# A change to a kernel

A Trainium2 kernel in raw Bass. Each change is traced through the code before it is run; then its result is given, and at the end why.

## The inputs

From the reference program:

~~~python
D_MODEL = 1024
BATCH = 1
SEQ = 1024
DEPTH = 1
GLA_HEADS = 4
GLA_DK = 64
GLA_DV = 128
GLA_RANK = 16
GLA_TAU = 16.0
GLA_CHUNK = 64
SGU_GROUPS = 4
SGU_DC = 128
SGU_CHUNK = 128
D_FF = 4 * D_MODEL
EPS = 1e-6
GLA_QK = GLA_HEADS * GLA_DK
GLA_V = GLA_HEADS * GLA_DV
SGU_W = SGU_GROUPS * SGU_DC
D_MIX = GLA_V + SGU_W
IN_SIZES = (GLA_QK, GLA_QK, GLA_V, GLA_V, GLA_RANK, GLA_RANK, SGU_W, SGU_W)
D_IN = GLA_QK * 2 + GLA_V * 2 + GLA_RANK * 2 + SGU_W * 2
SPLIT_POINTS = (GLA_QK, 2 * GLA_QK, 2 * GLA_QK + GLA_V, 2 * GLA_QK + 2 * GLA_V,
                2 * GLA_QK + 2 * GLA_V + GLA_RANK, 2 * GLA_QK + 2 * GLA_V + 2 * GLA_RANK,
                2 * GLA_QK + 2 * GLA_V + 2 * GLA_RANK + SGU_W)
_first_inputs = first_inputs
_narrow_inputs = first_inputs
D_MIX_2 = 2 * D_MODEL
D_SSM = D_MIX_2 // 2
SSM_HEAD_DIM = 64
SSM_HEADS = D_SSM // SSM_HEAD_DIM
SSM_GROUPS = 2
SSM_HEADS_PER_GROUP = SSM_HEADS // SSM_GROUPS
D_STATE = 128
D_CONV = 5
CHUNK = 128
def setup_inputs(seed=0):
    out = dict(first_inputs(seed))
    for name, value in second_inputs(seed + 1).items():
        if name != "x":
            out[name + "_2"] = value
    for name, value in third_inputs(seed + 2).items():
        if name != "x":
            out[name + "_3"] = value
    return out
def setup_inputs(seed=0):
    import zlib
    import numpy as np
    out = dict(_drawn_inputs(seed))
    spreads = {}
    factors = {}
    for name, (base, spread) in spreads.items():
        noise = np.random.default_rng([zlib.crc32(name.encode()), seed]).standard_normal(out[name].shape)
        drawn = base * np.exp(spread * noise) if base else spread * noise
        out[name] = __import__('jax').numpy.asarray(drawn.astype(out[name].dtype))
    for name, factor in factors.items():
        out[name] = (out[name] * factor).astype(out[name].dtype)
    return out
~~~

## The kernel

This version passes the check below. Parts that the changes do not touch are left out, as marked.

~~~python
import math
from contextlib import ExitStack
from itertools import chain, islice
import numpy as np
import concourse.bass as bass
from concourse import mybir
F32 = mybir.dt.float32
F32R = mybir.dt.float32r
I32 = mybir.dt.int32
ALU = mybir.AluOpType
ACT = mybir.ActivationFunctionType
AX = mybir.AxisListType
ADD, SUB, MUL, MAX, MIN = ALU.add, ALU.subtract, ALU.mult, ALU.max, ALU.min
ALPHA = 2.0 ** 0.25
S = 1024
NT = 8
class Queue:
    def __init__(self, sem):
        self.sem, self.n, self.items = sem, 0, []
    def __call__(self, fn, *a, w=(), inc=True, **k):
        self.n += inc
        self.items.append((fn, a, k, list(w), self.sem if inc else None, 1))
        return (self.sem, self.n)
    def dma(self, fn, out, in_, sem, w=()):
        self.items.append((fn, (out, in_), {}, list(w), sem, 16))
    def later(self, fn):
        self.items.append((fn, None, None, [], None, 0))
    def now(self):
        return (self.sem, self.n)
    def emit(self, eng):
        seen = {}
        def wait(w):
            for sem, v in w:
                if v > 0 and seen.get(id(sem), 0) < v:
                    eng.wait_ge(sem, v)
                    seen[id(sem)] = v
# ... lines 37 to 45 left out
    def __init__(self, t):
        self.t, self._w, self.held = t, [], False
    @property
    def w(self):
        return self._w
    @w.setter
    def w(self, toks):
        self._w, self.held = toks, False
class Ring:
    def __init__(self, ts):
        self.s, self.i = [Slot(t) for t in ts], -1
    def get(self):
        for _ in self.s:
            self.i = (self.i + 1) % len(self.s)
            if not self.s[self.i].held:
                self.s[self.i].held = True
                return self.s[self.i]
        raise RuntimeError("no slot is free")
def weave(*parts):
    live = [[g, n, 0] for g, n in parts]
    while live:
        x = min(live, key=lambda x: (x[2] + 0.5) / x[1])
        x[2] += 1
        try:
            next(x[0])
        except StopIteration:
            live.remove(x)
def steps(g):
    for _ in g:
        pass
def bc(ap, shape):
    return ap.broadcast_to(shape)
def build(nc, A, out, upto=3, tap=None):
    ctx = ExitStack()
    with ctx:
        program(nc, A, out, ctx, upto, tap)
def program(nc, A, out, ctx, upto, tap):
    names = [0]
    def sbt(c, shape, dt=F32):
        names[0] += 1
        return c.enter_context(nc.sbuf_tensor(f"t{names[0]}", shape, dt))
    def sem(name):
        return ctx.enter_context(nc.semaphore(name))
    PE, AC, DV, PO = (Queue(sem(n)) for n in ("s_pe", "s_ac", "s_dv", "s_po"))
    SP = Queue(sem("s_sp"))
    T, V, G, C = nc.tensor, nc.vector, nc.gpsimd, nc.scalar
    dram = nc.dram_tensor
    YM = dram("ym_scratch", [2048, S], F32, kind="Internal").ap()
    XD = dram("x_scratch", [S, 1024], F32, kind="Internal").ap()
    ZG = dram("zg_scratch", [1024, S], F32, kind="Internal").ap()
    ZS = dram("zs_scratch", [8, 128, 1024], F32, kind="Internal").ap()
    GS = dram("gs_scratch", [16, 128, 1024], F32, kind="Internal").ap()
    YC = dram("yc_scratch", [1024, S], F32, kind="Internal").ap()
# ... lines 99 to 101 left out
    def dma(q, out_, in_, w=()):
        d = dsem[dcount[0] % len(dsem)]
        dcount[0] += 1
        before = [(d[0], d[1])] if d[1] else []
        d[1] += 16
        fn = {id(SP): nc.sync.dma_start, id(PO): G.dma_start, id(AC): C.dma_start}[id(q)]
        q.dma(fn, out_, in_, d[0], w=list(w) + before)
        return (d[0], d[1])
    HTh = sbt(ctx, [128, 8, S], F32R)
    HTl = sbt(ctx, [128, 8, S], F32R)
    WR = [sbt(ctx, [128, 2048]) for _ in range(2)]
    WH = [sbt(ctx, [128, 2048], F32R) for _ in range(2)]
    WL = [sbt(ctx, [128, 2048], F32R) for _ in range(2)]
# ... lines 115 to 119 left out
    PC = sbt(ctx, [128, 4 * 128])
    ss = sbt(ctx, [128, 64])
    st = sbt(ctx, [128, 64])
    PD = Ring([ctx.enter_context(nc.psum_tensor(f"pd{i}", [128, 512], F32)) for i in range(4)])
    PQt = [ctx.enter_context(nc.psum_tensor(f"pq{i}", [128, 1024], F32)) for i in range(2)]
    PB = Ring([PQt[0][:, 0:512], PQt[0][:, 512:1024], PQt[1][:, 0:512], PQt[1][:, 512:1024]])
    NR = 2
# ... lines 127 to 130 left out
    def load_unit(i):
        def go(wait):
            if i >= len(units):
                return
            if i >= NR:
                wait([(s_wh, i - NR + 1), (s_wl, i - NR + 1)])
            sz, pieces = units[i]
            for k, (o, src) in enumerate(pieces):
                ins = nc.sync.dma_start(o(WR[i % NR]), src)
                ins.then_inc(s_wr[i % NR], 16)
        SP.later(go)
    def need(i):
        return (s_wr[i % NR], sum(16 * len(units[j][1]) for j in range(i % NR, i + 1, NR)))
    def split_unit(i):
        def hi(wait):
            if i < len(units):
                wait([need(i)] + ([freed[i - 2]] if i >= 2 else []))
                n = units[i][0]
                C.activation(WH[i % 2][:, 0:n], WR[i % NR][:, 0:n], ACT.Copy).then_inc(s_wh, 1)
        def lo(wait):
            if i < len(units):
                wait([need(i), (s_wh, i + 1)])
                n = units[i][0]
                V.tensor_tensor(WL[i % 2][:, 0:n], WR[i % NR][:, 0:n],
                                  WH[i % 2][:, 0:n].bitcast(F32), SUB).then_inc(s_wl, 1)
        AC.later(hi)
        DV.later(lo)
    class Unit:
        def __init__(self, pieces, k, c):
# ... lines 160 to 172 left out
            self.w = [(s_wh, i + 1), (s_wl, i + 1)]
        def done(self):
            freed[self.i] = PE.now()
    def unit(W, parts, k0=0, k=8):
        c = sum(n for _, n in parts)
        pieces, o = [], 0
        for c0, n in parts:
            src = W[k0 * 128:(k0 + k) * 128, c0:c0 + n].rearrange("(k p) c -> p k c", p=128)
            def dst(t, o=o, n=n):
                return t[:, 0:k * c].rearrange("p (k c) -> p k c", k=k)[:, :, o:o + n]
            pieces.append((dst, src))
            o += n
        return Unit(pieces, k, c)
    def mms(out_, pairs, w, first=True, last=True, inc=True, start=None, by_k=()):
        n = len(pairs)
        tok = None
        for j, (l, r) in enumerate(pairs):
            s_ = (first and j == 0) if start is None else (start and j == 0)
            tok = PE(T.matmul, out_, l, r, start=s_, stop=(last and j == n - 1),
                     skip_group_check=True, inc=(inc and j == n - 1),
                     w=(list(w) if j == 0 else []) + (by_k[j // 3] if by_k and j % 3 == 0 else []))
        return tok
    def three(lh, ll, rh, rl):
        return [(lh, rh), (lh, rl), (ll, rh)]
    HT = Slot(None)
    HT.k = []
    def fm(u, m0, th, kk=8, w=()):
        b = PD.get()
        sl = slice(th * 512, th * 512 + 512)
        pairs = []
        for k in range(kk):
            pairs += three(u.h[:, k, m0:m0 + 128], u.l[:, k, m0:m0 + 128], HTh[:, k, sl], HTl[:, k, sl])
        t = mms(b.t[:, :], pairs, b.w + u.w + ([] if HT.k else HT.w) + list(w), by_k=HT.k)
        return b, t
    def tm(u, c0, n, tts, kk=8):
        b = PD.get()
        t = None
        for j, tt in enumerate(tts):
            sl = slice(tt * 128, tt * 128 + 128)
            pairs = []
            for k in range(kk):
                pairs += three(HTh[:, k, sl], HTl[:, k, sl], u.h[:, k, c0:c0 + n], u.l[:, k, c0:c0 + n])
            t = mms(b.t[:, j * n:(j + 1) * n], pairs, b.w + u.w + ([] if HT.k else HT.w),
                    inc=(j == len(tts) - 1), by_k=HT.k)
        return b, t
    def fence(extra=()):
        w = [q.now() for q in (PE, AC, DV, PO)] + list(extra) + [(d[0], d[1]) for d in dsem if d[1]]
        for q in (PE, AC, DV, PO, SP):
            q.later(lambda wait, w=w: wait(w))
# ... lines 222 to 228 left out
    CST = PO(G.affine_select, out=Linc[:, :], in_=ones[:, :], compare_op=ALU.is_ge, fill=0.0,
             base=0, pattern=[[-1, 128]], channel_multiplier=1)
    def rsqrt(dst, src, scale, eps, w):
        n = src.shape[-1]
        t = DV(V.tensor_scalar, dst, src, scale, eps, MUL, ADD, w=w)
        return PO(G.tensor_tensor, dst, dst, nhalf[:, 0:n], ALU.pow, w=[t])
    col = {}
    def columns(c, n0, parts):
        PR = sbt(c, [128, 128])
# ... lines 238 to 250 left out
    def vec(ap):
        return ap.rearrange("(k p) -> k p", p=128)
    def pc(name, i=0):
        c = col[name] + i
        return PC[:, c:c + 1]
    lam = sbt(ctx, [128, 4])
    ph = ExitStack()
# ... lines 258 to 289 left out
    def row_bcast(c, ap):
        n = ap.shape[-1]
        r = sbt(c, [128, n])
        return r, dma(SP, r[:, :], ap.partition_broadcast(128))
    def load_X(X, src):
        v = src.rearrange("(t p) d -> p t d", p=128)
        return [dma(SP, X[:, tt, :], v[:, tt, :]) for tt in range(NT)]
    def store_X(X, dst, w):
        v = dst.rearrange("(t p) d -> p t d", p=128)
        return [dma(SP, v[:, tt, :], X[:, tt, :], w=w[tt] if isinstance(w[0], list) else w) for tt in range(NT)]
    def split_HT(k, sl, src, scale, w):
        if scale is None:
            t1 = AC(C.activation, HTh[:, k, sl], src, ACT.Copy, w=w)
            t2 = DV(V.tensor_tensor, HTl[:, k, sl], src, HTh[:, k, sl].bitcast(F32), SUB, w=[t1] + w)
        else:
            t1 = AC(C.activation, HTh[:, k, sl], src, ACT.Copy, scale=scale, w=w)
            t2 = DV(V.scalar_tensor_tensor, HTl[:, k, sl], src, scale, HTh[:, k, sl].bitcast(F32), MUL, SUB,
                    w=[t1] + w)
        return t1, t2
    def squares(X, th, wt):
        a, b = PB.s[0], PB.s[1]
        for tt in range(th * 4, th * 4 + 4):
            t = AC(C.activation, PQt[0][:, :], X[:, tt, :], ACT.Square, accum_out=ss[:, 16 + tt:17 + tt],
                   w=list(wt[tt]) + a.w + b.w + [AC.now()])
        a.w, b.w = [t], [t]
        return t
    def rstd(th, t):
        sl = slice(16 + th * 4, 20 + th * 4)
        return rsqrt(st[:, sl], ss[:, sl], 1.0 / 1024, 1e-6, [t])
    def to_HT(srcs, th, ws, gname):
        for k in range(8):
            b = PD.get()
            for j in range(4):
                t = PE(T.transpose, b.t[:, j * 128:(j + 1) * 128], srcs[j][:, k * 128:(k + 1) * 128], ident[:, :],
                       w=b.w + [ws[j]], inc=(j == 3))
            t1, t2 = split_HT(k, slice(th * 512, th * 512 + 512), b.t[:, :], pc(gname, k) if gname else None, [t])
            b.w = [t1, t2]
            yield
        HT.w, HT.k = [t1, t2], []
# ... lines 329 to 331 left out
        sl, tok = [XN.get() for _ in range(8)], [None] * 8
        def scaled(tt, r):
            c = 16 + tt
            tok[tt] = DV(V.tensor_scalar, sl[tt].t[:, :], X[:, tt, :], st[:, c:c + 1], None, MUL,
                         w=[r] + list(wt[tt]) + sl[tt].w)
        for tt in range(4):
            scaled(tt, rs[0])
        r1 = rstd(1, tsq)
        for k, _ in enumerate(to_HT([x.t for x in sl[0:4]], 0, tok[0:4], gname)):
            if k % 2 == 1:
                scaled(4 + k // 2, r1)
        steps(to_HT([x.t for x in sl[4:8]], 1, tok[4:8], gname))
        for x in sl:
            x.w = [PE.now()]
    def rms_heads(O, n, d, sq, w, eps, name_scale=None):
        t = AC(C.activation, sq, O, ACT.Square, w=w)
        t = DV(V.tensor_reduce, ss[:, 0:n], sq, AX.X, ADD, w=[t])
        t = rsqrt(st[:, 0:n], ss[:, 0:n], 1.0 / d, eps, [t])
        return DV(V.tensor_tensor, O, O, bc(st[:, 0:n].unsqueeze(2), [128, n, d]), MUL, w=[t])
    def load_HT(got):
        reads = [PE.now()]
        HT.k = []
        for k, (s, td) in enumerate(got):
            t1 = AC(C.activation, HTh[:, k, :], s.t[:, :], ACT.Copy, w=[td] + reads)
            t2 = DV(V.tensor_tensor, HTl[:, k, :], s.t[:, :], HTh[:, k, :].bitcast(F32), SUB, w=[t1, td] + reads)
            s.w = [t1, t2]
            HT.k.append([t1, t2])
    def fetch(stage, src, w):
        got = []
        for k in range(8):
            s = stage.get()
            got.append((s, dma(AC, s.t[:, :], src[k * 128:(k + 1) * 128, :], w=s.w + w)))
        return got
    def add_proj(X, W, kg, xt, alpha=None):
# ... lines 366 to 382 left out
    ph = ExitStack()
    X = sbt(ph, [128, NT, 1024])
# ... lines 385 to 388 left out
    W = A["w_in"][0]
    ph = ExitStack()
# ... lines 391 to 393 left out
    qT, kT, bb = sbt(ph, [128, S]), sbt(ph, [128, S]), sbt(ph, [128, S])
    DE = sbt(ph, [128, 2, S])
    qin, kin, qx = sbt(ph, [128, S]), sbt(ph, [128, S]), sbt(ph, [128, S])
    vt = sbt(ph, [128, NT, 256])
# ... lines 398 to 400 left out
    O = sbt(ph, [128, NT, 2, 128])
# ... lines 402 to 418 left out
    for th in range(2):
# ... lines 420 to 428 left out
    def fm_store(u, m0, name, i, **how):
        s = stg.get()
        for th in range(2):
            b, t = fm(u, m0, th)
            t = AC(C.activation, s.t[:, th * 512:th * 512 + 512], b.t[:, :], w=[t] + s.w, **how)
            b.w = [t]
            if th == 1:
                gs_tok[name] = [dma(SP, GS[i], s.t[:, :], w=[t])]
                s.w = gs_tok[name]
            yield
# ... lines 439 to 478 left out
    def qk_first():
        u = unit(W, [(0, 128), (256, 128)])
        for th in range(2):
            sl = slice(th * 512, th * 512 + 512)
            b, t = fm(u, 0, th)
            qkv[0].append(AC(C.mul, qT[:, sl], b.t[:, :], 0.125, w=[t]))
            b.w = qkv[0][-1:]
            b, t = fm(u, 128, th)
            qkv[1].append(DV(V.tensor_copy, kT[:, sl], b.t[:, :], w=[t]))
            b.w = qkv[1][-1:]
        u.done()
    def v_first():
        u = unit(W, [(512, 256)])
        for t4 in range(4):
            b, t = tm(u, 0, 256, [2 * t4, 2 * t4 + 1])
            qkv[2].append(AC(C.copy, vt[:, 2 * t4:2 * t4 + 2, :], b.t[:, :].rearrange("p (a c) -> p a c", a=2),
                             w=[t]))
            b.w = qkv[2][-1:]
            yield
        u.done()
    def gla(pt, d, tq, tk, tv):
        D, E = DE[:, 0, :], DE[:, 1, :]
        for th in range(2):
# ... lines 502 to 523 left out
        t2 = AC(C.activation, E, D, ACT.Exp, scale=-1.0, w=[t])
# ... lines 525 to 533 left out
        for th in range(2):
# ... lines 535 to 639 left out
    ph = ExitStack()
# ... lines 641 to 649 left out
    VS = Ring([sbt(ph, [128, NT, 2, 128]) for _ in range(2)])
    UT = Ring([sbt(ph, [128, 2, S]) for _ in range(2)])
# ... lines 652 to 678 left out
    ph = ExitStack()
    X = sbt(ph, [128, NT, 1024])
# ... lines 681 to 694 left out
    eg, t2 = row_bcast(ph2, A["ln_emb_g_2"])
# ... lines 696 to 719 left out
        for tt in range(NT):
# ... lines 721 to 739 left out
    def ln_stats(X, th, wt):
        mv = st[:, 32:48]
        for tt in range(th * 4, th * 4 + 4):
            t1 = DV(V.bn_stats, ss[:, 0:6], X[:, tt, 0:512], w=list(wt[tt]) + [DV.now()])
            t2 = DV(V.bn_stats, ss[:, 6:12], X[:, tt, 512:1024])
            t3 = DV(V.bn_aggr, mv[:, 2 * tt:2 * tt + 2], ss[:, 0:12], w=[t2])
        var = mv.rearrange("p (t c) -> p t c", c=2)
        sl = slice(th * 4, th * 4 + 4)
        t = DV(V.tensor_scalar, st[:, sl], var[:, sl, 1], 1.0, 1e-5, MUL, ADD, w=[t3])
        return PO(G.tensor_tensor, st[:, sl], st[:, sl], nhalf[:, 0:4], ALU.pow, w=[t])
    def ln_apply(X, gr, br, th, w):
        mv = st[:, 32:48]
        toks = []
        for tt in range(th * 4, th * 4 + 4):
            t1 = DV(V.tensor_scalar, X[:, tt, :], X[:, tt, :], mv[:, 2 * tt:2 * tt + 1], st[:, tt:tt + 1],
                    SUB, MUL, w=w)
            t2 = DV(V.tensor_tensor, X[:, tt, :], X[:, tt, :], gr[:, :], MUL, w=[t1])
            toks.append(PO(G.tensor_tensor, X[:, tt, :], X[:, tt, :], br[:, :], ADD, w=[t2]))
        return toks
    def layernorm(X, gr, br, wt, w):
        a, b = ln_stats(X, 0, wt), ln_stats(X, 1, wt)
        return ln_apply(X, gr, br, 0, [a] + w) + ln_apply(X, gr, br, 1, [b] + w)
    def rms_scale(X, th, r, g, w):
        return [[DV(V.scalar_tensor_tensor, X[:, tt, :], X[:, tt, :], st[:, 16 + tt:17 + tt], g[:, :], MUL, MUL,
                    w=[r] + w)] for tt in range(th * 4, th * 4 + 4)]
# ... lines 765 to 776 left out
    for th in range(2):
# ... lines 778 to 781 left out
    W = A["w_in_2"][0]
    ph = ExitStack()
# ... lines 784 to 792 left out
    XS = [sbt(ph, [128, NT, 256]) for _ in range(2)]
    BC = [[sbt(ph, [128, S]), sbt(ph, [128, S]), sbt(ph, [128, NT, 128])] for _ in range(2)]
    y = sbt(ph, [128, NT, 512])
    PR = [sbt(ph, [128, S + 4])]
# ... lines 797 to 813 left out
    def hv(x):
        return x.rearrange("p (h d) -> p h d", h=4)
    small = []
    flat = (lambda x: x[:, :, :].rearrange("p a b -> p (a b)"))
    def ssm_steps():
# ... lines 819 to 837 left out
        mms(bvv[:, :, 16:32], [(Linc[:, :], dA[:, :, 16:32])], (), inc=False)
        t = mms(b.t[:, 256:512], [(ones[:, :], flat(dA))], ())
        t1 = DV(V.tensor_copy, acs[:, :, :], bvv, w=[t])
        yield
        t1 = DV(V.tensor_tensor, flat(wd), b.t[:, 256:512], flat(acs), SUB, w=[t1])
        t2 = AC(C.activation, flat(dcy), b.t[:, 256:512], ACT.Exp, w=[t1])
        b.w = [t2, t1]
# ... lines 845 to 848 left out
    def ssm_dense(i):
        g, half = i // 2, i % 2
        xs, (BT, CT, Bt) = XS[i % 2], BC[g]
        w0 = gone.get(i - 2, [])
        for n in ([1, 0] if half == 0 else [0]):
            if n == 0:
                u = unit(W, [(1024 + i * 256, 256)])
                ms = [2 * i, 2 * i + 1]
            else:
                u = unit(W, [(2048 + g * 128, 128), (2304 + g * 128, 128)])
                ms = [8 + g, 10 + g]
            for mi, m in enumerate(ms):
                p = Pad.get()
                for th in range(2):
                    b, t = fm(u, mi * 128, th)
                    tp = AC(C.copy, p.t[:, 2 + th * 512:2 + th * 512 + 512], b.t[:, :], w=[t, pz] + p.w)
                    b.w = [tp]
                    yield
# ... lines 867 to 873 left out
                p.w = [t]
                dst = a.t if m < 8 else (BT if m == 8 + g else CT)
                t = AC(C.activation, dst[:, :], a.t[:, :], ACT.Silu, w=[t] + w0)
                tB.setdefault(g, []).append(t)
                last = t
                if m != 10 + g:
                    for th in range(2):
                        b = PB.get()
                        for j in range(4):
                            tt = th * 4 + j
                            last = PE(T.transpose, b.t[:, j * 128:(j + 1) * 128], dst[:, tt * 128:(tt + 1) * 128],
                                      ident[:, :], w=b.w + [t], inc=(j == 3))
                        o = xs[:, th * 4:th * 4 + 4, (m % 2) * 128:(m % 2) * 128 + 128] if m < 8 else \
                            Bt[:, th * 4:th * 4 + 4, :]
                        t2 = AC(C.copy, o, b.t[:, :].rearrange("p (a c) -> p a c", a=4), w=[last] + w0)
                        b.w = [t2]
                        (tX.setdefault(i, []) if m < 8 else tB[g]).append(t2)
                        yield
                a.w = [last]
            u.done()
    def ssm_skip(i):
        g, half = i // 2, i % 2
        xs = XS[i % 2]
        for tt in range(NT):
            ytok[tt] = PO(G.tensor_tensor, hv(y[:, tt, half * 256:half * 256 + 256]), hv(xs[:, tt, :]),
                          bc(Dr[:, i * 4:i * 4 + 4].unsqueeze(2), h4), MUL, w=tX[i] + [ct[4]] + gone.get("y", []))
    def ssm_scan(i, d):
        g, half = i // 2, i % 2
        xs, (BT, CT, Bt) = XS[i % 2], BC[g]
        S_ = St[d]
        tri, strict = (Uinc, Lst) if d == 0 else (Linc, Ust)
        h0 = d * 16 + i * 4
        hs = slice(h0, h0 + 4)
        order = list(range(8)) if d == 0 else list(range(7, -1, -1))
        ts, tz = None, gone.get("s%d" % d)
        def scaled(tt):
            e = Er.get()
            for j in range(4):
                te = AC(C.mul, e.t[:, j, :], strict[:, :], dA[:, tt, h0 + j:h0 + j + 1], w=small + e.w + [tstr])
            return tt, e, te
        def front(tt, e, te):
            sl = slice(tt * 128, tt * 128 + 128)
            b = PB.get()
            t = mms(b.t[:, 0:128], [(BT[:, sl], CT[:, sl])], b.w + tB[g])
            cb = Cb.get()
            tcb = DV(V.tensor_tensor, cb.t[:, :], b.t[:, 0:128], tri[:, :], MUL, w=[t] + cb.w)
            b.w = [tcb]
            b = PB.get()
            for j in range(4):
                t = mms(b.t[:, j * 128:(j + 1) * 128], [(e.t[:, j, :], tri[:, :])], b.w + [te], inc=(j == 3))
            te = AC(C.activation, e.t[:, :, :], b.t[:, :].rearrange("p (a c) -> p a c", a=4), ACT.Exp, w=[t])
            b.w = [te]
            return tt, cb, tcb, e, te
        pend = front(*scaled(order[0]))
        yield
        for n, tt in enumerate(order):
            _, cb, tcb, e, te = pend
            sl = slice(tt * 128, tt * 128 + 128)
            Y = PD.get()
            if n > 0:
                t = mms(Y.t[:, 256:512], [(CT[:, sl], S_[:, :])], Y.w + [ts] + tB[g], inc=False)
            if n < 7:
                xw = Xw.get()
                txw = PO(G.tensor_tensor, hv(xw.t[:, :]), hv(xs[:, tt, :]), bc(wd[:, tt, hs].unsqueeze(2), h4),
                         MUL, w=tX[i] + small + xw.w)
            for j in range(4):
                tg = DV(V.scalar_tensor_tensor, e.t[:, j, :], e.t[:, j, :], dt_[:, tt, h0 + j:h0 + j + 1],
                        cb.t[:, :], MUL, MUL, w=[te, tcb])
            cb.w = [tg]
            if n < 7:
# ... lines 944 to 948 left out
            for j in range(4):
                t = mms(Y.t[:, j * 64:j * 64 + 64], [(e.t[:, j, :], xs[:, tt, j * 64:j * 64 + 64])],
                        Y.w + [tg] + tX[i], inc=(j == 3))
            tz = [t]
# ... lines 953 to 966 left out
            if n < 7:
                b = PB.get()
                t = mms(b.t[:, 0:256], [(Bt[:, tt, :], xw.t[:, :])], b.w + [txw] + tB[g])
                xw.w = [t]
                if n == 0:
# ... lines 972 to 978 left out
    def ssm_gate(i):
        u = unit(W, [(i * 256, 256)])
        for n in range(2):
            a = Acc.get()
            for th in range(2):
# ... lines 984 to 990 left out
                yield
        u.done()
    def ssm_fetch(i):
        for n in range(2):
            a = Acc.get()
            tz_[i, n] = a, dma(SP, a.t[:, :], ZS[i * 2 + n], w=a.w + [tz_[i, n]])
    def ssm_mul(i):
        half = i % 2
        for n in range(2):
            a, td = tz_[i, n]
            o = y[:, 4 * n:4 * n + 4, half * 256:(half + 1) * 256]
            t = DV(V.tensor_tensor, o, o, a.t[:, :].rearrange("p (a c) -> p a c", a=4), MUL,
                   w=[td] + [ytok[4 * n + j] for j in range(4)])
            for j in range(4):
                ytok[4 * n + j] = t
            a.w = [t]
    def ssm_out(g):
        for tt in range(8):
            tr = Tr.get()
            t = AC(C.activation, tr.t[:, :], y[:, tt, :], ACT.Square, accum_out=ss[:, tt:tt + 1],
                   w=[ytok[tt]] + tr.w)
            tr.w = [t]
        t = rsqrt(st[:, 0:8], ss[:, 0:8], 1.0 / 512, 1e-5, [t])
        t = DV(V.tensor_tensor, y[:, :, :], y[:, :, :], bc(st[:, 0:8].unsqueeze(2), [128, 8, 512]), MUL, w=[t])
        for m in range(4):
            a = Acc.get()
            for th in range(2):
                b = PB.get()
                for j in range(4):
                    t_ = PE(T.transpose, b.t[:, j * 128:(j + 1) * 128], y[:, th * 4 + j, m * 128:(m + 1) * 128],
                            ident[:, :], w=b.w + [t], inc=(j == 3))
                ty = AC(C.mul, a.t[:, th * 512:th * 512 + 512], b.t[:, :], pc("ssm_g", g * 4 + m), w=[t_] + a.w)
                b.w = [ty]
            r = (g * 4 + m) * 128
            ysp.append(dma(SP, YM[r:r + 128, :], a.t[:, :], w=[ty]))
            a.w = [ysp[-1]]
            yield
        gone["y"] = [PE.now()]
    def ssm_side(i):
        if i != 1:
            yield from ssm_gate(i)
        if i < 3:
            yield from ssm_dense(i + 1)
        if i == 0:
            yield from ssm_gate(1)
        ssm_fetch(i)
    weave((ssm_steps(), 30), (ssm_dense(0), 30))
    for i in range(4):
        ssm_skip(i)
        parts = [(ssm_scan(i, 0), 33), (ssm_scan(i, 1), 33)]
        parts.append((ssm_side(i), [24, 26, 20, 4][i]))
        weave(*parts)
        ssm_mul(i)
        gone[i] = [PE.now(), DV.now(), PO.now()]
        if i % 2 == 1:
            steps(ssm_out(i // 2))
            gone[i] = [PE.now(), DV.now(), PO.now()]
    fence()
    ph.close()
    ph = ExitStack()
    WD = 1920
    bias = sbt(ph, [128, WD])
    HB = [[sbt(ph, [128, S]) for _ in range(3)] + [sbt(ph, [128, NT, 128])] for _ in range(2)]
    vT = sbt(ph, [128, S])
    SR = Ring([sbt(ph, [128, 2, S]) for _ in range(3)])
    WT = Ring([sbt(ph, [128, 8, 512])])
    tmp = Ring([sbt(ph, [128, 512]) for _ in range(2)])
    sm = Ring([sbt(ph, [128, 8]) for _ in range(4)])
    o128 = sbt(ph, [128, 128])
    epsc = sbt(ph, [128, 1])
    to128 = DV(V.memset, o128[:, :], 1.0 / 128)
    teps = DV(V.memset, epsc[:, :], 1e-5)
    PQ = [Slot(PQt[0]), Slot(PQt[1])]
    t = PO(G.iota, bias[:, :], pattern=[[-1, WD]], base=896, channel_multiplier=1,
           allow_small_or_imprecise_dtypes=True)
    tbias = [AC(C.activation, bias[:, :], bias[:, :], ACT.Abs, w=[t])]
    tD, hgone = {}, {}
    def att_dense(h):
        qT, kT, gT, vt = HB[h % 2]
        w0 = hgone.get(h - 2, [])
        u = unit(W, [(2592 + h * 128, 128), (3616 + h * 128, 128)])
        tD[h] = []
        for m, dst in enumerate((qT, kT)):
            for th in range(2):
                b, t = fm(u, m * 128, th)
                t = AC(C.copy, dst[:, th * 512:th * 512 + 512], b.t[:, :], w=[t] + w0)
                b.w = [t]
                tD[h].append(t)
                yield
        u.done()
        u = unit(W, [(4640 + h * 128, 128), (5664 + h * 128, 128)])
        for th in range(2):
            b, t = fm(u, 0, th)
            t = AC(C.copy, vT[:, th * 512:th * 512 + 512], b.t[:, :], w=[t] + hgone.get("vT", []))
            b.w = [t]
            yield
        for th in range(2):
            b = PD.get()
            for j in range(4):
                tt = th * 4 + j
                t_ = PE(T.transpose, b.t[:, j * 128:(j + 1) * 128], vT[:, tt * 128:(tt + 1) * 128],
                        ident[:, :], w=b.w + [t], inc=(j == 3))
            t2 = AC(C.copy, vt[:, th * 4:th * 4 + 4, :], b.t[:, :].rearrange("p (a c) -> p a c", a=4), w=[t_] + w0)
            b.w = [t2]
            tD[h].append(t2)
            yield
        hgone["vT"] = [t_]
        for th in range(2):
            b, t = fm(u, 128, th)
            t = AC(C.activation, gT[:, th * 512:th * 512 + 512], b.t[:, :], ACT.Silu, w=[t] + w0)
            b.w = [t]
            tD[h].append(t)
            yield
        u.done()
    def att(h):
        qT, kT, gT, vt = HB[h % 2]
        tbias[0] = AC(C.mul, bias[:, :], bias[:, :], -4.0 if h == 0 else 0.5, w=[tbias[0], DV.now()])
        tb = tbias[0]
        def scores(tt):
            s, x = SR.get(), sm.get()
            qk = []
            for sh in range(2):
                for r in range(2):
                    rows = slice(64 * r, 64 * r + 64)
                    qk.append(mms(PQ[r].t[:, sh * 512:sh * 512 + 512],
                                  [(qT[rows, tt * 128:tt * 128 + 128], kT[rows, sh * 512:sh * 512 + 512])],
                                  PQ[r].w + tD[h]))
            for r in range(2):
                t = DV(V.tensor_tensor_reduce, out=s.t[:, r, :], in0=PQ[r].t[:, :],
                       in1=bias[:, 896 - 128 * tt:896 - 128 * tt + 1024], scale=0.125, scalar=-3.0e38,
                       op0=ADD, op1=MAX, accum_out=x.t[:, r:r + 1], w=[qk[2 + r], tb] + s.w + x.w)
                PQ[r].w = [t]
            t = DV(V.tensor_scalar, x.t[:, 2:4], x.t[:, 0:2], -1.0, None, MUL, w=[t])
            for r in range(2):
                t2 = AC(C.activation, s.t[:, r, :], s.t[:, r, :], ACT.Exp, bias=x.t[:, 2 + r:3 + r],
                        accum_out=x.t[:, 4 + r:5 + r], w=[t])
            return tt, s, x, t2
        def mixed(tt, s, x, t2):
            t = DV(V.reciprocal, x.t[:, 6:8], x.t[:, 4:6], w=[t2])
            t0 = AC(C.mul, s.t[:, 0, :], s.t[:, 0, :], x.t[:, 6:7], w=[t])
            t = DV(V.tensor_tensor, x.t[:, 5:6], x.t[:, 7:8], lam[:, 3:4], MUL, w=[t])
            t = DV(V.scalar_tensor_tensor, s.t[:, 0, :], s.t[:, 1, :], x.t[:, 5:6], s.t[:, 0, :], MUL, ADD,
                   w=[t, t0])
            x.w = [t]
            return t
        wt, wtoks = None, []
        pend = [scores(0)]
        yield
        pend.append(scores(1))
        yield
        for tt in range(NT):
            if tt % 4 == 0:
                wt, wtoks = WT.get(), []
            _, s, x, t2 = pend[0]
            t = mixed(*pend.pop(0))
            yield
            if tt < 6:
                pend.append(scores(tt + 2))
            yield
            for q2 in range(2):
                b = PD.get()
                for j in range(4):
                    t_ = PE(T.transpose, b.t[:, j * 128:(j + 1) * 128],
                            s.t[:, 0, (q2 * 4 + j) * 128:(q2 * 4 + j + 1) * 128], ident[:, :], w=b.w + [t],
                            inc=(j == 3))
                o = wt.t[:, q2 * 4:q2 * 4 + 4, (tt % 4) * 128:(tt % 4) * 128 + 128]
                i_ = b.t[:, :].rearrange("p (a c) -> p a c", a=4)
                if q2 == 0:
                    t2 = AC(C.copy, o, i_, w=[t_] + wt.w)
                else:
                    t2 = DV(V.tensor_copy, o, i_, w=[t_] + wt.w)
                b.w = [t2]
                wtoks.append(t2)
            s.w = [t_]
            yield
            if tt % 4 == 3:
                th = tt // 4
                sl = slice(th * 512, th * 512 + 512)
                b = PD.get()
                t_ = mms(b.t[:, :], [(vt[:, j, :], wt.t[:, j, :]) for j in range(8)], b.w + wtoks + tD[h])
                wt.w = [t_]
                o, q = tmp.get(), tmp.get()
                t1 = AC(C.copy, o.t[:, :], b.t[:, :], w=[t_] + o.w)
                t2 = AC(C.activation, q.t[:, :], b.t[:, :], ACT.Square, w=[t_] + q.w)
                b.w = [t2]
                b = PD.get()
                t2 = mms(b.t[:, :], [(o128[:, :], q.t[:, :])], b.w + [t2, to128])
                t2 = AC(C.activation, q.t[:, :], b.t[:, :], ACT.Ln, bias=epsc[:, 0:1], w=[t2, teps])
                b.w = [t2]
                t2 = AC(C.activation, q.t[:, :], q.t[:, :], ACT.Exp, scale=-0.5, w=[t2])
                gs = gT[:, sl]
                t1 = DV(V.scalar_tensor_tensor, gs, o.t[:, :], pc("subln"), gs, MUL, MUL, w=[t1] + tD[h])
                ty = DV(V.tensor_tensor, gs, gs, q.t[:, :], MUL, w=[t1, t2])
                o.w, q.w = [t1], [ty]
                r = (8 + h) * 128
                ysp.append(dma(SP, YM[r:r + 128, sl], gs, w=[ty]))
                yield
        hgone[h] = [PE.now(), DV.now()] + ysp[-2:]
    steps(att_dense(0))
    for h in range(8):
        if h < 7:
            weave((att(h), 27), (att_dense(h + 1), 10))
        else:
            steps(att(h))
    fence()
    ph.close()
    ph = ExitStack()
    X = sbt(ph, [128, NT, 1024])
    phs = ExitStack()
    stage = Ring([sbt(phs, [128, S]) for _ in range(8)])
    load_HT(fetch(stage, YM[0:1024, :], ysp))
    xt = load_X(X, XD)
    gr, t1 = row_bcast(phs, A["ln_g_2"][0])
    br, t2 = row_bcast(phs, A["ln_b_2"][0])
    got = fetch(stage, YM[1024:2048, :], ysp)
    add_proj(X, A["w_out_2"][0], 0, xt, ALPHA)
    load_HT(got)
    wt = add_proj(X, A["w_out_2"][0], 1, xt)
    toks = layernorm(X, gr, br, wt, [t1, t2])
    if upto == 2:
        stx = store_X(X, out[0], [[x] for x in toks])
        phs.close()
        ph.close()
        finish(nc, ctx, PE, AC, DV, PO, SP, stx)
        return
    stx = store_X(X, XD, [[x] for x in toks])
    norm_HT(X, stage, [[x] for x in toks], "g3")
    fence()
    phs.close()
    ph.close()
    W = A["w_in_3"][0]
    ph = ExitStack()
    PR = [sbt(ph, [128, S + 30]) for _ in range(2)]
    for p in PR:
        pz = PO(G.memset, p[:, 0:30], 0.0)
    Pad = Ring(PR)
    Acc = Ring([sbt(ph, [128, S]) for _ in range(2)])
    Sg_ = Ring([sbt(ph, [128, S]) for _ in range(6)])
    o128 = sbt(ph, [128, 128])
    to128 = DV(V.memset, o128[:, :], 1.0 / 128)
    eps = sbt(ph, [128, 1])
    teps = DV(V.memset, eps[:, :], 1e-6)
    ycs = []
    def taps(k, g):
        return pc("cw3a", 8 * k + g) if k < 16 else pc("cw3b", 8 * (k - 16) + g)
    cin, cacc = {}, {}
    def conv_dense(g):
        u = unit(W, [(g * 128, 128), (1024 + g * 128, 128)])
        p, sg = Pad.get(), Sg_.get()
        for th in range(2):
            sl = slice(th * 512, th * 512 + 512)
            b1, t1 = fm(u, 128, th)
            t1 = AC(C.activation, sg.t[:, sl], b1.t[:, :], ACT.Sigmoid, w=[t1] + sg.w)
            b1.w = [t1]
            yield
            b2, t2 = fm(u, 0, th)
            tp = DV(V.tensor_tensor, p.t[:, 30 + th * 512:30 + th * 512 + 512], b2.t[:, :], sg.t[:, sl], MUL,
                    w=[t2, t1, pz] + p.w)
            b2.w = [tp]
            yield
        u.done()
        sg.w = [tp]
        cin[g] = (p, tp)
    def conv_light(g):
        p, tp = cin[g]
        a = Acc.get()
        t = AC(C.activation, a.t[:, :], p.t[:, 0:S], ACT.Identity, scale=taps(0, g), bias=pc("cb3", g),
               w=[tp] + a.w)
        for k in range(1, 31):
            t = DV(V.scalar_tensor_tensor, a.t[:, :], p.t[:, k:k + S], taps(k, g), a.t[:, :], MUL, ADD, w=[t])
            yield
        p.w = [t]
        cacc[g] = (a, t)
    def conv_tail(g):
# ... lines 1265 to 1267 left out
        for th in range(2):
            sl = slice(th * 512, th * 512 + 512)
            b = PB.get()
            t1 = mms(b.t[:, :], [(o128[:, :], a.t[:, sl])], b.w + [t, to128])
            t1 = DV(V.tensor_tensor, a.t[:, sl], a.t[:, sl], b.t[:, :], SUB, w=[t1])
            b.w = [t1]
            yield
            t2 = AC(C.activation, sg.t[:, sl], a.t[:, sl], ACT.Square, w=[t1] + sg.w)
            b = PB.get()
            t2 = mms(b.t[:, :], [(o128[:, :], sg.t[:, sl])], b.w + [t2])
            t2 = AC(C.activation, sg.t[:, sl], b.t[:, :], ACT.Ln, bias=eps[:, 0:1], w=[t2, teps])
            b.w = [t2]
# ... lines 1280 to 1289 left out
    def gate_dense(n):
        u = unit(W, [(2048 + n * 256, 256)])
        for m in range(2):
            sg = Sg_.get()
            for th in range(2):
                b, t = fm(u, m * 128, th)
                t = AC(C.activation, sg.t[:, th * 512:th * 512 + 512], b.t[:, :], ACT.Silu, w=[t] + sg.w)
                b.w = [t]
# ... lines 1298 to 1300 left out
            sg.w = [zgs[-1]]
        u.done()
    def conv_side(g):
        if g % 2 == 1:
            yield from gate_dense(g // 2)
        if g < 7:
            yield from conv_dense(g + 1)
    steps(conv_dense(0))
    for g in range(8):
        parts = [(conv_light(g), 31), (conv_side(g), 8 if g % 2 else 4)]
        if g > 0:
            parts.append((conv_tail(g - 1), 11))
        weave(*parts)
    steps(conv_tail(7))
    fence()
    ph.close()
    ph = ExitStack()
# ... lines 1318 to 1323 left out
    LV = [64, 32, 16, 8, 4, 2, 1]
    tm_ = []
    for l, w_ in enumerate(LV):
        nb = 64 // w_
        mfv = Mf[:, :].rearrange("p (b h t) -> p b h t", b=nb, h=2)
# ... lines 1329 to 1338 left out
    t = DV(V.tensor_tensor, lb1[:, :], l0, l1, MAX)
    t = DV(V.tensor_tensor, lb[:, :], l0, lb1[:, :], SUB, w=[t])
    t = DV(V.tensor_tensor, lb1[:, :], l1, lb1[:, :], SUB, w=[t])
    t = AC(C.activation, lb[:, :], lb[:, :], ACT.Exp, w=[t])
    t = AC(C.activation, lb1[:, :], lb1[:, :], ACT.Exp, w=[t])
# ... lines 1344 to 1347 left out
    HB = [[sbt(ph, [128, S]) for _ in range(4)] + [sbt(ph, [128, NT, 128])] for _ in range(2)]
    vT = sbt(ph, [128, S])
    Dr_ = Ring([sbt(ph, [128, S]) for _ in range(3)])
    Zr = Ring([sbt(ph, [128, S]) for _ in range(3)])
    At = sbt(ph, [128, NT, 128])
    tAz = PO(G.memset, At[:, :, :], 0.0)
    kdt = sbt(ph, [128, NT, 128])
    O = sbt(ph, [128, NT, 128])
    Sr = Ring([sbt(ph, [128, 128]) for _ in range(2)])
    dec = sbt(ph, [128, 8])
    yh = []
    tD, hgone = {}, {}
    def rec_dense(h):
        qT, kT, bT, gT, vt = HB[h % 2]
        w0 = hgone.get(h - 2, [])
        tD[h] = []
        u = unit(W, [(4096 + h * 128, 128), (3072 + h * 128, 128)])
        for th in range(2):
            sl = slice(th * 512, th * 512 + 512)
            b, t = fm(u, 0, th)
            tf = AC(C.activation, bT[:, sl], b.t[:, :], ACT.Sigmoid, w=[t] + w0)
            tk = AC(C.activation, kT[:, sl], b.t[:, :], ACT.Sigmoid, scale=-1.0, w=[t] + w0)
            b.w = [tk]
            yield
        for th in range(2):
            b, t = fm(u, 128, th)
            tq = AC(C.activation, qT[:, th * 512:th * 512 + 512], b.t[:, :], ACT.Silu, w=[t] + w0)
            b.w = [tq]
            yield
        u.done()
        u = unit(W, [(5120 + h * 128, 128), (6144 + h * 128, 128)])
        for th in range(2):
            b, t = fm(u, 128, th)
            tq = AC(C.activation, gT[:, th * 512:th * 512 + 512], b.t[:, :], ACT.Silu, w=[t] + w0)
            b.w = [tq]
            yield
        for th in range(2):
            b, t = fm(u, 0, th)
            t = AC(C.copy, vT[:, th * 512:th * 512 + 512], b.t[:, :], w=[t] + hgone.get("vT", []))
            b.w = [t]
            yield
        u.done()
        for th in range(2):
            b = PD.get()
            for j in range(4):
                tt = th * 4 + j
                t_ = PE(T.transpose, b.t[:, j * 128:(j + 1) * 128], vT[:, tt * 128:(tt + 1) * 128],
                        ident[:, :], w=b.w + [t], inc=(j == 3))
            tv = AC(C.copy, vt[:, th * 4:th * 4 + 4, :], b.t[:, :].rearrange("p (a c) -> p a c", a=4),
                    w=[t_] + w0)
            b.w = [tv]
            yield
        hgone["vT"] = [t_]
        tD[h] = [tv]
    def rec(h):
        q, k, bb, gT, v = HB[h % 2]
        q, k, bb = q[:, :], k[:, :], bb[:, :]
        td = tD[h]
        ow = hgone.get(h - 1, [])
        t = DV(V.tensor_scalar, bb, bb, lb1[:, h:h + 1], lb[:, h:h + 1], MUL, ADD, w=td + [tlb])
# ... lines 1408 to 1411 left out
        tb = DV(V.tensor_tensor_scan, bb, M128[:, :], dd.t[:, :], 0.0, op0=MUL, op1=ADD, w=[t, tM])
# ... lines 1413 to 1421 left out
            def v4(x):
                return x.rearrange("p (b h t) -> p b h t", h=2, t=w_)
# ... lines 1424 to 1466 left out
        for th in range(2):
# ... lines 1468 to 1477 left out
        for th in range(2):
# ... lines 1479 to 1510 left out
        hgone[h] = [t]
# ... lines 1512 to 1515 left out
        for th in range(2):
# ... lines 1517 to 1527 left out
        hgone[h] = [PE.now(), AC.now(), DV.now(), PO.now()] + yh[-1:]
# ... lines 1529 to 1536 left out
    ph = ExitStack()
    X = sbt(ph, [128, NT, 1024])
# ... lines 1539 to 1570 left out
        for th in range(2):
# ... lines 1572 to 1618 left out
    def _(e):
        SP.emit(e)
    @block.tensor
    def _(e):
        PE.emit(e)
    @block.vector
    def _(e):
        DV.emit(e)
    @block.scalar
    def _(e):
        AC.emit(e)
    @block.gpsimd
    def _(e):
        PO.emit(e)
_INS = [
# ... lines 1634 to 1640 left out
def kernel(**inputs):
# ... lines 1642 to 1647 left out
    for name in _INS:
        a = _np.ascontiguousarray(inputs[name])
        arrays[f"in_{name}_dram"] = a
        args[name] = nc.dram_tensor(f"in_{name}_dram", a.shape, _mybir.dt.from_np(a.dtype),
                                    kind="ExternalInput").ap()
    o = nc.dram_tensor("out_0_dram", (1, 1024, 1024), F32, kind="ExternalOutput").ap()
# ... lines 1654 to 1657 left out
~~~

## The check

Each version is built for the chip and then run in the instruction-level simulator with its race detector on. The run must end, and the outputs must be finite and agree with the reference within bounds. A version can fail by a data race, a semaphore race, a deadlock, NaN or inf, wrong values, a read of memory that it has not written, or a refusal by the build. The simulator fills memory that was never written with NaN and refuses most reads of bytes that still belong to an earlier tile.

## Change 1, to the kernel above

~~~diff
--- before.py
+++ after.py
@@ -1050,8 +1050,10 @@
     ph = ExitStack()
     WD = 1920
     bias = sbt(ph, [128, WD])
-    HB = [[sbt(ph, [128, S]) for _ in range(3)] + [sbt(ph, [128, NT, 128])] for _ in range(2)]
-    vT = sbt(ph, [128, S])
+    QS = [sbt(ph, [128, S], F32R) for _ in range(2)]
+    KS = [sbt(ph, [128, S], F32R) for _ in range(2)]
+    KL = sbt(ph, [128, S], F32R)
+    HB = [[sbt(ph, [128, S]), sbt(ph, [128, NT, 128])] for _ in range(2)]
     SR = Ring([sbt(ph, [128, 2, S]) for _ in range(3)])
     WT = Ring([sbt(ph, [128, 8, 512])])
     tmp = Ring([sbt(ph, [128, 512]) for _ in range(2)])
@@ -1064,37 +1066,27 @@
     t = PO(G.iota, bias[:, :], pattern=[[-1, WD]], base=896, channel_multiplier=1,
            allow_small_or_imprecise_dtypes=True)
     tbias = [AC(C.activation, bias[:, :], bias[:, :], ACT.Abs, w=[t])]
-    tD, hgone = {}, {}
-    def att_dense(h):
-        qT, kT, gT, vt = HB[h % 2]
+    tD, tQ, scored, hgone = {}, {}, {}, {}
+    LO, HI = slice(0, 64), slice(64, 128)
+    def att_vg(h):
+        gT, vt = HB[h % 2]
         w0 = hgone.get(h - 2, [])
-        u = unit(W, [(2592 + h * 128, 128), (3616 + h * 128, 128)])
         tD[h] = []
-        for m, dst in enumerate((qT, kT)):
-            for th in range(2):
-                b, t = fm(u, m * 128, th)
-                t = AC(C.copy, dst[:, th * 512:th * 512 + 512], b.t[:, :], w=[t] + w0)
-                b.w = [t]
-                tD[h].append(t)
-                yield
-        u.done()
         u = unit(W, [(4640 + h * 128, 128), (5664 + h * 128, 128)])
         for th in range(2):
             b, t = fm(u, 0, th)
-            t = AC(C.copy, vT[:, th * 512:th * 512 + 512], b.t[:, :], w=[t] + hgone.get("vT", []))
+            vT = tmp.get()
+            t = AC(C.copy, vT.t[:, :], b.t[:, :], w=[t] + vT.w)
             b.w = [t]
             yield
-        for th in range(2):
             b = PD.get()
             for j in range(4):
-                tt = th * 4 + j
-                t_ = PE(T.transpose, b.t[:, j * 128:(j + 1) * 128], vT[:, tt * 128:(tt + 1) * 128],
+                t_ = PE(T.transpose, b.t[:, j * 128:(j + 1) * 128], vT.t[:, j * 128:(j + 1) * 128],
                         ident[:, :], w=b.w + [t], inc=(j == 3))
             t2 = AC(C.copy, vt[:, th * 4:th * 4 + 4, :], b.t[:, :].rearrange("p (a c) -> p a c", a=4), w=[t_] + w0)
-            b.w = [t2]
+            b.w, vT.w = [t2], [t_]
             tD[h].append(t2)
             yield
-        hgone["vT"] = [t_]
         for th in range(2):
             b, t = fm(u, 128, th)
             t = AC(C.activation, gT[:, th * 512:th * 512 + 512], b.t[:, :], ACT.Silu, w=[t] + w0)
@@ -1102,8 +1094,31 @@
             tD[h].append(t)
             yield
         u.done()
+    def att_qk(h):
+        tQ[h] = []
+        u = unit(W, [(2592 + h * 128, 128), (3616 + h * 128, 128)])
+        for m in range(2):
+            for th in range(2):
+                sl = slice(th * 512, th * 512 + 512)
+                b, t = fm(u, m * 128, th)
+                w = [t] + (scored[h - 1] if h else [])
+                D = QS if m == 0 else KS
+                AC(C.copy, D[0][LO, sl], b.t[LO, :], w=w)
+                ta = AC(C.copy, D[1][HI, sl], b.t[HI, :])
+                if m == 0:
+                    L0, L1 = D[0][HI, sl], D[1][LO, sl]
+                else:
+                    AC(C.copy, D[0][HI, sl], b.t[LO, :])
+                    ta = AC(C.copy, D[1][LO, sl], b.t[HI, :])
+                    L0, L1 = KL[LO, sl], KL[HI, sl]
+                DV(V.tensor_tensor, L0, b.t[LO, :], D[0][LO, sl].bitcast(F32), SUB, w=w + [ta])
+                te = DV(V.tensor_tensor, L1, b.t[HI, :], D[1][HI, sl].bitcast(F32), SUB)
+                b.w = [te]
+                tQ[h] += [ta, te]
+                yield
+        u.done()
     def att(h):
-        qT, kT, gT, vt = HB[h % 2]
+        gT, vt = HB[h % 2]
         tbias[0] = AC(C.mul, bias[:, :], bias[:, :], -4.0 if h == 0 else 0.5, w=[tbias[0], DV.now()])
         tb = tbias[0]
         def scores(tt):
@@ -1111,10 +1126,12 @@
             qk = []
             for sh in range(2):
                 for r in range(2):
-                    rows = slice(64 * r, 64 * r + 64)
-                    qk.append(mms(PQ[r].t[:, sh * 512:sh * 512 + 512],
-                                  [(qT[rows, tt * 128:tt * 128 + 128], kT[rows, sh * 512:sh * 512 + 512])],
-                                  PQ[r].w + tD[h]))
+                    qs, ks = slice(tt * 128, tt * 128 + 128), slice(sh * 512, sh * 512 + 512)
+                    rows = HI if r else LO
+                    qk.append(mms(PQ[r].t[:, ks], [(QS[r][:, qs], KS[r][:, ks]), (QS[r][rows, qs], KL[rows, ks])],
+                                  PQ[r].w + tQ[h]))
+            if tt == 7:
+                scored[h] = [qk[-1]]
             for r in range(2):
                 t = DV(V.tensor_tensor_reduce, out=s.t[:, r, :], in0=PQ[r].t[:, :],
                        in1=bias[:, 896 - 128 * tt:896 - 128 * tt + 1024], scale=0.125, scalar=-3.0e38,
@@ -1186,10 +1203,13 @@
                 ysp.append(dma(SP, YM[r:r + 128, sl], gs, w=[ty]))
                 yield
         hgone[h] = [PE.now(), DV.now()] + ysp[-2:]
-    steps(att_dense(0))
+    steps(att_vg(0))
+    steps(att_qk(0))
     for h in range(8):
         if h < 7:
-            weave((att(h), 27), (att_dense(h + 1), 10))
+            a = att(h)
+            weave((islice(a, 19), 19), (att_vg(h + 1), 7))
+            weave((a, 9), (att_qk(h + 1), 4))
         else:
             steps(att(h))
     fence()
~~~

### Trace

1. The hunks.
- Hunk 1: the fp32 `qT`, `kT` of `HB` and `vT` go; `QS[0..1]`, `KS[0..1]`, `KL` come, each `[128, S]` F32R. `HB` keeps `gT`, `vt`.
- Hunk 2: `att_dense` becomes `att_vg`; `vT` is a `tmp` slot per half; `hgone["vT"]` goes, `vT.w = [t_]` comes.
- Hunk 3: new `att_qk`: `PD` banks copied by ScalarE and subtracted by VectorE into 64-partition halves; waits on `scored[h - 1]`.
- Hunk 4: `scores` issues two F32R matmuls (128 rows, then 64 rows) per bank of `PQ[r]`; sets `scored[h]`.
- Hunk 5: new driver with two weaves per head.

2. Space. Removed: 4 × 4 KiB (`qT`, `kT`, twice) and 4 KiB (`vT`), 20 KiB. Added: 5 × 4 KiB. The total is unchanged.

3. Is `scored[h]` set before `att_qk(h + 1)` reads it? `att` yields after `scores(0)` (1) and `scores(1)` (2), then three times per `tt`, four for `tt` 3 and 7. `tt` 0: 3 to 5; 1: 6 to 8; 2: 9 to 11; 3: 12 to 15; 4: 16 to 18; 5: 19 after `mixed`. `islice(a, 19)` stops there, so `scores(7)` is issued by the first `next(a)` of the second weave. Keys there: `a` 0.5/9 = 0.056, `att_qk` 0.5/4 = 0.125, so `a` runs first and sets `scored[h]`. The key exists when `att_qk` first reads it, and `tQ[h]` is complete before `att(h)` starts, since each weave drains its parts.

4. Overwrite of the single `QS`, `KS`, `KL`. The first copy of each trip waits `w = [t] + scored[h - 1]`, and the first subtraction waits `w + [ta]`. `qk[-1]` is the last score matmul of head h-1; the Trainium skill, TensorE: Matmul & The Clock Gate, states that matmuls complete in program order, so it covers all PE reads. `t` is a still later matmul. The unwaited copies follow a blocking `wait_ge` on the same engine. VectorE also read `D[0][LO, sl]`, `D[1][HI, sl]` in the previous head; `scores` of head h-1 waited on `tQ[h - 1]`, which holds every `te`, so the chain runs through PE.

5. Inside `att_qk`. The subtraction reads `D[0][LO, sl]`, written by the first copy. Every `AC(...)` increments `s_ac`, and `ta` is the last count of the trip, so `w + [ta]` needs all two or four copies counted. The same wait keeps VectorE off the PSUM bank until ScalarE is done. `b.w = [te]` counts both subtractions, which follow `ta`, so the bank is released after all readers. The four copies write disjoint partitions or tensors.

6. Coverage and values. m = 0: `QS[0]` = [q0 high; q0 low], `QS[1]` = [q1 low; q1 high]. m = 1: `KS[0]` = [k0 high; k0 high], `KS[1]` = [k1 high; k1 high], `KL` = [k0 low; k1 low]. Both `th` are written, so all 128 × 1024 elements of the five tensors exist before the first read. For r = 0 the first matmul gives q0h·k0h + q0l·k0h, the second, `QS[0][LO]` with `KL[LO]`, q0h·k0l. For r = 1 the first gives q1l·k1h + q1h·k1h, the second, `QS[1][HI]` with `KL[HI]`, q1h·k1l. These are the three terms of `three`. `mms` starts the group at j = 0 only.

7. Operand legality. The moves between partitions 0 and 64 (`D[0][HI, sl]` from `b.t[LO, :]`) start on quadrant boundaries and span 64 partitions; whether the build limits such a shift, the Trainium skill does not say. Each subtraction has one PSUM and one SBUF input, both starting at the same partition. All writers of the F32R operands write through F32R views. Both operands of the 64-row matmul start at the same partition.

8. Do two row tiles write one bank? Before, each bank took one matmul. Now bank `PQ[0][:, 0:512]` takes a 128-row matmul and then one on rows 0 to 63; `PQ[1]` takes a 128-row one and then rows 64 to 127, with no semaphore between, as `w` goes only to j = 0. The Trainium skill, PSUM — Partial Sum Buffer, says different row tiles must not reach one bank together, and measured the collision for row tiles of one tiling mode. Here the full matmul occupies rows 0 to 127, which include the rows of the second, so they are not disjoint tiles. The neighbour sequence is full(bank A), LO(A), full(C), HI(C), full(B), LO(B), full(D), HI(D): the disjoint tiles LO and HI always write different tensors, `PQt[0]` and `PQt[1]`. A detector that compares tile positions alone could still flag full against HI; this remains a risk.

9. The `tmp` ring, two slots, now three users. First-weave keys: `att_vg` steps at (k + 0.5)/7 = 0.071, 0.214, 0.357, 0.5, ...; `a` at (j + 0.5)/19. `vT` is taken at k = 0, released at k = 1, taken at k = 2, released at k = 3 (0.5). `o, q = tmp.get(), tmp.get()` for `tt` 3 is in step 15, j = 14, key 0.76, after both releases, and both are released within that step. For `tt` 7 it is in the second weave, where `att_qk` takes no `tmp` slot. `get` never runs dry. The write of `vT.t` waits `vT.w`, and `o` and `q` wait `o.w`, `q.w`; these hold the last readers of the slot, `[t_]` of the transposes or `[t1]` or `[ty]`. This replaces `hgone["vT"]`.

10. `PD` slots: each `get` in `att_vg` and `att_qk` is released before the next `yield`. The transposes wait `[t]`, the copy of their own half.

11. `HB` and units. `gT`, `vt` writes keep `w0 = hgone.get(h - 2)`, set when `att(h - 2)` ended, before `att_vg(h)` starts. Readers keep `tD[h]`. Units run strictly vg(0), qk(0), vg(1), qk(1), each `done()` before the next `unit`; `Unit.__init__` is partly left out. No wait names a token issued later on any queue: `scored` and `tQ` point backward in trace order, which leaves no cycle.

12. Weighing. No certain fault was found. The riskiest new access is the overwrite of `QS`, `KS`, `KL` by `att_qk(h + 1)`, closed by `w = [t] + (scored[h - 1] if h else [])`. Open risks, in order: a refusal by the build of the partition-shifted F32R writes or the 64-row F32R matmul, then a bank conflict report on the mixed-tile group. The forecast is a pass.

Verdict before the run: it passes the check (chance of passing: 66 in 100).

### Result

The version passed the check.

## Why change 1 passed

A near version failed with a data race:

~~~text
PsumBankConflict: PSUM bank conflict (core 0): DVE READ(pd3) and the earlier Activation READ(pd3) both use PSUM bank 3, partitions 0-31, and nothing orders them: the earlier instruction is Activation instruction #828 and engine DVE is only synchronized with Activation instructions through #826.
Prior Instruction I-30715 : ACT TensorCopy out=[dt.float32r@t121_set+65536:[[1024, 64], [1, 512]]] in=[dt.float32@pd3_set:[[512, 64], [1, 512]]]  update:S[s_ac]++1
[cut]
~~~

From that version to this one (the hunks that bear on the fault; 3 others are left out):

~~~diff
--- before.py
+++ after.py
@@ -1102,19 +1104,16 @@
                 w = [t] + (scored[h - 1] if h else [])
                 D = QS if m == 0 else KS
-                ta = AC(C.copy, D[0][LO, sl], b.t[LO, :], w=w)
-                tb = AC(C.copy, D[1][HI, sl], b.t[HI, :], w=w)
+                AC(C.copy, D[0][LO, sl], b.t[LO, :], w=w)
+                ta = AC(C.copy, D[1][HI, sl], b.t[HI, :])
                 if m == 0:
-                    tc = DV(V.tensor_tensor, D[0][HI, sl], b.t[LO, :], D[0][LO, sl].bitcast(F32), SUB, w=w + [ta])
-                    te = DV(V.tensor_tensor, D[1][LO, sl], b.t[HI, :], D[1][HI, sl].bitcast(F32), SUB, w=w + [tb])
-                    b.w = [ta, tb, tc, te]
+                    L0, L1 = D[0][HI, sl], D[1][LO, sl]
                 else:
-                    tc = AC(C.copy, D[0][HI, sl], b.t[LO, :], w=w)
-                    tb2 = AC(C.copy, D[1][LO, sl], b.t[HI, :], w=w)
-                    td = DV(V.tensor_tensor, KL[LO, sl], b.t[LO, :], D[0][LO, sl].bitcast(F32), SUB, w=w + [ta])
-                    te = DV(V.tensor_tensor, KL[HI, sl], b.t[HI, :], D[1][HI, sl].bitcast(F32), SUB, w=w + [tb])
-                    b.w = [tb2, te]
-                    tb, tc = tb2, tc
-                    tQ[h] += [td]
-                tQ[h] += [ta, tb, tc, te]
+                    AC(C.copy, D[0][HI, sl], b.t[LO, :])
+                    ta = AC(C.copy, D[1][LO, sl], b.t[HI, :])
+                    L0, L1 = KL[LO, sl], KL[HI, sl]
+                DV(V.tensor_tensor, L0, b.t[LO, :], D[0][LO, sl].bitcast(F32), SUB, w=w + [ta])
+                te = DV(V.tensor_tensor, L1, b.t[HI, :], D[1][HI, sl].bitcast(F32), SUB)
+                b.w = [te]
+                tQ[h] += [ta, te]
                 yield
         u.done()
~~~

The tightest place is the PSUM bank of `b` in `att_qk`, read by both ScalarE and VectorE. The Trainium skill, PSUM — Partial Sum Buffer, states that two engines on one bank × quadrant collide, reads against reads included, with error 1004 and wrong data. Here `ta` is rebound to the last ScalarE copy of the trip, and the first subtraction waits `w=w + [ta]`, so VectorE enters the bank only after all two or four copies have been counted on `s_ac`.

In the near version `ta` was the first copy. For `m == 1`, `td` read `b.t[LO, :]` after `w + [ta]` alone, while `tc = AC(C.copy, D[0][HI, sl], b.t[LO, :], w=w)`, two ScalarE instructions later, read the same partitions. The message fits: VectorE is synchronized through #826, the unordered read is #828, partitions 0-31 of `pd3`, with a 64-partition F32R output at offset 65536 = 64 × 1024 into `t121`, that is from partition 64. The only ScalarE copy from `LO` into `HI` of the first tensor of a pair is `tc`, into `KS[0][HI, sl]`. For `m == 0` the only unwaited copy read `HI`, other quadrants.

The overwrite of `QS`, `KS` and `KL` rests on `w`. The split driver sets `scored[h - 1]` before `att_qk` reads it, so `t` is a later count of `s_pe` and already implies that wait. The pass settles nothing about the chip, where the mixed 128-row and 64-row matmuls into one bank were not run.

The trace in hindsight. Step 5 decided it: "The same wait keeps VectorE off the PSUM bank until ScalarE is done" names the line that the near version lacked. Step 12 ranked the overwrite of `QS`, `KS`, `KL` as riskiest and left out the shared bank read, where the near version broke. The result settles both open doubts for the check: the build accepts the partition-shifted F32R writes and the 64-row matmul (step 7), and the detector does not flag the mixed-tile group (step 8). Step 4 rested on `emit` and step 11 on `Unit.__init__`, both partly left out.

To carry over. When ScalarE and VectorE both read one PSUM bank, check that whichever engine comes later waits on the other's last earlier read of each 32-partition quadrant it touches, not only on the copy whose output it consumes.
